# A change to a kernel

A Trainium2 kernel in raw Bass. Each change is traced through the code before it is run; then its result is given, and at the end why.

## The inputs

From the reference program:

~~~python
D_MODEL = 1024
BATCH = 1
SEQ = 256
DEPTH = 2
GRID_W = 64
CTX_LEN = 256
HEAD_DIM = 64
MIX_W = D_MODEL
Q_BLOCK = 128
ROPE_THETA = 10000.0
DIFF_HEADS = MIX_W // 2 // (2 * HEAD_DIM)
DIFF_QK = DIFF_HEADS * 2 * HEAD_DIM
DIFF_V = DIFF_HEADS * 2 * HEAD_DIM
GQA_HEADS = MIX_W // 2 // HEAD_DIM
GQA_KV_HEADS = max(1, GQA_HEADS // 4)
GQA_GROUP = GQA_HEADS // GQA_KV_HEADS
GQA_Q = GQA_HEADS * HEAD_DIM
GQA_KV_W = GQA_KV_HEADS * HEAD_DIM
AB_Q = DIFF_QK + GQA_Q
AB_KV = DIFF_QK + DIFF_V + 2 * GQA_KV_W
AB_OUT = DIFF_V + GQA_Q
WINDOW = 128
WIN_HEADS = MIX_W // 2 // HEAD_DIM
WIN_KV_HEADS = max(1, WIN_HEADS // 4)
WIN_GROUP = WIN_HEADS // WIN_KV_HEADS
WIN_Q = WIN_HEADS * HEAD_DIM
WIN_KV_W = WIN_KV_HEADS * HEAD_DIM
NA_HEADS = MIX_W // 2 // HEAD_DIM
NA_W = NA_HEADS * HEAD_DIM
NA_ROWS_MAX = 8
NA_COLS = 16
CD_Q = WIN_Q + NA_W
CD_KV = 2 * WIN_KV_W + 2 * NA_W
CD_OUT = WIN_Q + NA_W
N_GROUPS = 4
EXPERTS_PER_GROUP = 8
TOP_K_IN_GROUP = 2
MOE_BLOCK = 128
def setup_inputs(seed=0):
    out = dict(first_inputs(seed))
    for name, value in second_inputs(seed + 1).items():
        if name != "x":
            out[name + "_2"] = value
    return out
def setup_inputs(seed=0):
    import zlib
    import numpy as np
    out = dict(_drawn_inputs(seed))
    spreads = {}
    factors = {'mod_b': 5.454,
     'diff_lambda': 7.594,
     'diff_subln_g': 52.28,
     'gqa_qk_g': 63.425,
     'cd_w_out': 4.265,
     'win_sink': 40.815,
     'na_rpb': 51.881,
     'moe_b_group': 64.0,
     'moe_b_router': 54.472,
     'attn_sinks_2': 8.0}
    for name, (base, spread) in spreads.items():
        noise = np.random.default_rng([zlib.crc32(name.encode()), seed]).standard_normal(out[name].shape)
        drawn = base * np.exp(spread * noise) if base else spread * noise
        out[name] = jnp.asarray(drawn.astype(out[name].dtype))
    for name, factor in factors.items():
        out[name] = (out[name] * factor).astype(out[name].dtype)
    return out
~~~

## The kernel

This version passes the check below. Parts that the changes do not touch are left out, as marked.

~~~python
from contextlib import ExitStack
import numpy as np
import concourse.bass as bass
from concourse import mybir
ALU = mybir.AluOpType
ACT = mybir.ActivationFunctionType
AX = mybir.AxisListType
F32 = mybir.dt.float32
I32 = mybir.dt.int32
U32 = mybir.dt.uint32
P = 128
D = 1024
KC = D // P
TS = 256
HD = 64
DEPTH = 2
NE = 32
CAP = 64
FH = 512
RING = 6
NBLK = 48
FFN = 2816
FC = FFN // P
ALPHA = (2.0 * DEPTH) ** 0.25
SCALE = HD ** -0.5
# ... lines 26 to 29 left out
    parts, at = [], 0
# ... lines 31 to 66 left out
def program(nc, A, out):
    stack = ExitStack()
    with stack:
# ... lines 70 to 93 left out
        sinks = sb("sinks", [P, 24])
        convw = sb("convw", [P, DEPTH, 3, 4])
        bgr = sb("bgr", [P, 36])
        neglam = sb("neglam", [P, 4])
        small = sb("small", [P, 64])
# ... lines 99 to 104 left out
        PS = stack.enter_context(nc.psum_tensor("PS", [P, 8, 512], F32))
# ... lines 106 to 110 left out
        def CR(name, n):
            return C(name).rearrange("p (t k) -> p t k", t=n)
        ident = C("ident")
        def carve(at, *shape):
            n = int(np.prod(shape))
            v = W[:, at:at + n]
            names = "abcd"[:len(shape)]
            if len(shape) > 1:
                v = v.rearrange(f"p ({' '.join(names)}) -> p {' '.join(names)}",
                                **{names[i]: shape[i] for i in range(len(shape) - 1)})
            return v
        tiles = []
        def cols(name, w, n0, n=512):
            tiles.append((name, lambda r, n=n: r[:, 0:KC * n].rearrange("p (c n) -> p c n", c=KC),
                          w[:, n0:n0 + n].rearrange("(c p) n -> p c n", p=P)))
# ... lines 126 to 132 left out
        for l in range(DEPTH):
# ... lines 134 to 139 left out
            else:
                for n0, n in ((0, 512), (512, 512), (1024, 256), (1280, 512), (1792, 512)):
                    cols("in1", w_in, n0, n)
            cols(f"out{l}", w_o, 0)
            cols(f"out{l}", w_o, 512)
# ... lines 145 to 156 stand in the diff
            for j in range(6):
                n = min(512, FFN - 512 * j)
                cols(f"ffn_gate_{l}", A["w_ffn_gate_2"][l], 512 * j, n)
                cols(f"ffn_up_{l}", A["w_ffn_up_2"][l], 512 * j, n)
# ... lines 161 to 174 left out
        class Chain:
            def __init__(self, eng, name):
                self.eng, self.sem, self.n = eng, sem(name), 0
            def __call__(self, ins):
                self.n += 1
                ins.then_inc(self.sem, 1)
# ... lines 181 to 188 left out
        def end_stage(eng, name):
            stage_count[name] = stage_count.get(name, 0) + 1
            eng.drain().then_inc(sem("stage_ended"), 1)
            eng.wait_ge(sem("stage_ended"), 4 * stage_count[name])
# ... lines 193 to 207 left out
        def proj_list(l):
            L = []
            def feat(tile, m, dst, n, rms=None, rope=False):
                L.append(dict(tile=tile, kind="f", m=m, dst=dst, n=n, rms=rms, rope=rope))
            def toks(tile, c0, n, dst, nt=4):
                for t in range(nt):
                    L.append(dict(tile=tile, kind="t", c0=c0, n=n, tt=t, dst=dst[:, t, 0:n], rms=None, rope=False))
# ... lines 215 to 235 left out
        PROJ = [proj_list(0), proj_list(1)]
        qa2 = carve(0, 4, TS)
        qc2 = carve(1024, 4, TS)
        kc2 = carve(2048, 4, TS)
        kd2 = carve(3072, 2, TS)
        kraw2 = carve(3584, TS)
        va2 = carve(3840, 2, P)
        vc2 = carve(4096, 2, 512)
        bh2 = carve(5120, 4, TS)
        bb2 = carve(6144, 4, TS)
        bc2 = carve(7168, 4, TS)
# ... lines 247 to 272 stand in the diff
        def halves(k):
            return slice(HD * k, HD * k + HD)
        def units_of(stage):
            U = []
            if stage == "att0":
                for t in range(4):
# ... lines 279 to 285 left out
                    for hq in range(8):
                        i = hq % 2
                        kv = hq // 4
# ... lines 289 to 292 left out
            elif stage == "att1":
                for t in range(2):
                    for hq in range(8):
                        i, kv = hq % 2, hq // 4
                        U.append(dict(comps=[(q1T[halves(i), hq // 2, t * P:t * P + P], kT[halves(i), 4 + kv, :])],
                                      n=512, mask=(CR("near", 2)[:, t, :], TS, 1.0), sink=sinks[:, hq:hq + 1],
                                      diff=False, pb=HD * i, dv=HD,
                                      v=[VS[:, kc, kv * HD:kv * HD + HD] for kc in range(4)],
                                      out=o1T[halves(i), hq // 2, t * P:t * P + P]))
                    for hn in range(8):
                        i = hn % 2
                        U.append(dict(comps=[(q1T[halves(i), 4 + hn // 2, t * P:t * P + P], kT[halves(i), hn // 2, :])],
                                      n=512, mask=(rpbT[:, t, hn, :], TS, 1.0), sink=None,
# ... lines 306 to 338 stand in the diff
            return b[:, :, c, :] if T == 512 else b[:, 0, c, :]
        X = dict(xrow=carve(0, 4, D), xe=carve(4096, KC, CAP), hid=carve(4608, 512), sil=carve(5120, 512),
                 hidT=carve(5632, 4, CAP), ysb=carve(5888, 2, 512), sel=carve(6912, 4, CAP),
                 y1=carve(7680, 2, D), y2=carve(9728, 2, D), tz=carve(11776, 2, 512))
        rb = 12800
        R = {}
# ... lines 345 to 353 left out
        def proj_total(L):
            nr, np_ = sum(e["rms"] is not None for e in L), sum(e["rope"] for e in L)
            return dict(mm=len(L), evacuated=len(L), squared=nr, stat=nr, root=nr, normed=nr, rotated=np_, roped=np_)
        def att_total(s):
            u, j = len(UNITS[s]), len(comp_unit[s])
            return dict(scores=j, max=j, exp=j, probs=u, transposed=u, turned=u, pv=u, out=u)
# ... lines 360 to 373 stand in the diff
        def sig(tag, what):
            return sem(f"{family[tag]}_{what}")
        def at(tag, what, v):
            base = 0
            for t, totals in FAMILIES[family[tag]]:
                if t == tag:
                    return sig(tag, what), base + v
                base += totals[what]
        @block.tensor
        def _(pe):
            taken = [0]
            def take(name):
                seq = taken[0]
                assert tiles[seq][0] == name, (tiles[seq][0], name)
                assert len(used) == seq
                g, slot, n, _ = slot_of(seq)
                pe.wait_ge(loaded(g, slot), 16 * n)
                taken[0] += 1
                return tiles[seq][1](ring[:, slot, :])
            def release(s, v):
                used.append((s, v))
# ... lines 395 to 406 left out
            def project(tag, L, tile_name, x, wide):
                n_rms = n_rope = 0
                w, cur = None, -1
# ... lines 410 to 429 left out
                for g, e in enumerate(L):
                    if e["tile"] != cur:
                        w, cur = take(tile_name), e["tile"]
# ... lines 433 to 456 left out
            def attention(stage):
                U, cu = UNITS[stage], comp_unit[stage]
                for i in range(len(U) + 3):
# ... lines 460 to 477 left out
                    if 0 <= i - 3 < len(U):
                        v = i - 3
                        u = U[v]
                        pe.wait_ge(*at(stage, "turned", v + 1))
                        if v >= NO[stage]:
                            pe.wait_ge(*at(stage, "out", v - NO[stage] + 1))
# ... lines 484 to 487 left out
                        mm.then_inc(sig(stage, "pv"), 1)
# ... lines 489 to 498 left out
            def out_proj(tag, tile_name, T, x):
                for g in range(KC):
                    if g % 4 == 0:
                        w = take(tile_name)
                    for c in range(KC):
                        mm = pe.matmul(PS[:, g, 0:T], w[:, c, (g % 4) * P:(g % 4) * P + P], x[:, c, 0:T],
                                       start=(c == 0), stop=(c == KC - 1))
# ... lines 506 to 511 stand in the diff
                    if c == 0:
                        pe.wait_ge(*at(tag, "z", per_chunk(c + 7)))
                    o = PS[:, 0, 0:T].rearrange("p (s t) -> p s t", s=2) if T == 512 else PS[:, 0, 0:T]
                    mm = pe.matmul(o, C("mean_d"), hv(T, c), start=(c == 0), stop=(c == KC - 1))
                mm.then_inc(sig(tag, "mean"), 1)
                for c in range(KC):
# ... lines 518 to 520 left out
                    mm.then_inc(sig(tag, "var"), 1)
# ... lines 522 to 618 left out
            project("proj1", PROJ[1], "in1", a, True)
            attention("att1")
            out_proj("mix1", "out1", TS, o1T)
# ... lines 622 to 651 stand in the diff
                g = 0
                for j in range(6):
                    nm = min(4, FC - 4 * j)
                    for part, nm_ in ((0, f"ffn_gate_{l}"), (1, f"ffn_up_{l}")):
                        w = take(nm_)
                        for m in range(nm):
# ... lines 658 to 660 left out
                            if j and part == 1:
                                pe.wait_ge(*at(tag, "hid", k - 3))
                            for c in range(KC):
                                mm = pe.matmul(PS[:, 4 * part + m, 0:TS], w[:, c, m * P:m * P + P], h[:, 0, c, :],
                                               start=(c == 0), stop=(c == KC - 1))
# ... lines 666 to 677 stand in the diff
                    release(sem(f"down_{l}"), j + 1)
                norm(f"down_{l}", TS, lambda c: KC)
            assert taken[0] == len(tiles)
        @block.scalar
        def _(act):
# ... lines 683 to 690 left out
            act.dma_start(small[:, 0:16], A["cT"]).then_inc(sem("c_loaded"), 16)
# ... lines 692 to 701 left out
            act.activation(neglam[:, 1:3], neglam[:, 1:3], ACT.Exp).then_inc(sem("lam_exp"), 1)
            end_stage(act, "act")
            def project(tag, L, dup, rpb=False):
# ... lines 705 to 744 left out
            def attention(stage):
                U, cu = UNITS[stage], comp_unit[stage]
                B = att_bufs(ATT)
                for i in range(len(U) + 3):
                    if i < len(U):
                        u = U[i]
                        for j in range(u["j0"], u["j1"]):
                            act.wait_ge(*at(stage, "max", j + 1))
                            if j >= 4:
                                act.wait_ge(*at(stage, "transposed", cu[j - 4] + 1))
                            src = B["Sm"][:, j % 2, 0:u["n"]] if u["mask"] else PS[:, j % 4, 0:u["n"]]
                            if u["sink"] is not None:
                                act.activation(small[:, 24 + j % 8:25 + j % 8], u["sink"], ACT.Exp,
                                               bias=small[:, 8 + j % 8:9 + j % 8])
                            act.activation(B["Pm"][:, j % 4, 0:u["n"]], src, ACT.Exp, bias=small[:, 8 + j % 8:9 + j % 8],
                                           scale=SCALE, accum_out=small[:, 16 + j % 8:17 + j % 8])\
                               .then_inc(sig(stage, "exp"), 1)
                    if 0 <= i - 2 < len(U):
                        v = i - 2
                        act.wait_ge(*at(stage, "transposed", v + 1))
                        if v >= 2:
                            act.wait_ge(*at(stage, "pv", v - 1))
                        act.activation(B["PT"][:, v % 2, 0:U[v]["n"]], PS[:, 4 + v % 2, 0:U[v]["n"]], ACT.Copy)\
                           .then_inc(sig(stage, "turned"), 1)
                    if 0 <= i - 3 < len(U):
                        v = i - 3
                        u = U[v]
                        act.wait_ge(*at(stage, "pv", v + 1))
# ... lines 773 to 778 stand in the diff
                for m in range(4):
                    act.wait_ge(sem("subln_stat"), m + 1)
                    act.activation(carve(2048 + m * 512, 512), PS[:, m, :], ACT.Sqrt, bias=C("eps_rms"))\
                       .then_inc(sem("subln_root"), 1)
                end_stage(act, "act")
            def gated(tag, l, T):
                for g in range(KC):
# ... lines 786 to 788 left out
                    for s in range(T // TS):
                        ins = act.activation(carve(13824 + (g % 2) * 512 + s * TS, TS), PS[:, g, s * TS:s * TS + TS],
                                             ACT.Copy, scale=mods[:, l, 2 * KC + g, s:s + 1])
                    ins.then_inc(sig(tag, "gated"), 1)
            def norm(tag, T, gain, bias, extra=None):
                for c in range(KC):
# ... lines 795 to 800 left out
                    act.activation(o, hv(T, c), ACT.Square).then_inc(sig(tag, "squared"), 1)
# ... lines 802 to 809 left out
            def moe(l):
# ... lines 811 to 832 left out
                with engine_loop(act, 0, pairs) as i:
                    for s in range(2):
# ... lines 835 to 837 left out
                        with engine_loop(act, 0, n) as k:
# ... lines 839 to 850 left out
                            act.activation(X["ysb"][:, s, :], PS[:, 6 + s, :], ACT.Copy).then_inc(sem(f"y_copied{l}"), 1)
                            act.wait_ge(sem(f"y_copied{l}"), j2)
                            act.sem_inc(sem("act_step"), 1)
                            for h2 in range(2):
                                act.dma_start(Yd[bass.ds(b0 * CAP + k * CAP, CAP), h2 * 512:h2 * 512 + 512],
                                              X["ysb"][h2 * CAP:h2 * CAP + CAP, s, :]).then_inc(sem(f"y_stored{l}_{s}"), 16)
                for s in range(2):
                    total = act.value_load(sub_i[0:1, 4, 2 + s:3 + s], min_val=2, max_val=NBLK + 1)
                    act.wait_ge(sem(f"y_stored{l}_{s}"), total * 32)
# ... lines 860 to 869 left out
            project("proj1", PROJ[1], (kraw, kT[:, 4:6, :], 512), rpb=True)
            attention("att1")
            gated("mix1", 1, TS)
# ... lines 873 to 888 stand in the diff
                    j, m = divmod(k, 4)
                    act.wait_ge(*at(tag, "mm", 8 * j + m + 1))
# ... lines 891 to 897 stand in the diff
        @block.vector
        def _(dve):
            link = Chain(dve, "dve_link")
            dve.wait_ge(sem("params"), 16 * 15)
            lv = carve(0, 4, HD)
            link(dve.tensor_tensor(carve(256, 2, HD), lv[:, 0:4:2, :], lv[:, 1:4:2, :], ALU.mult))
            dve.tensor_reduce(neglam[:, 1:3], carve(256, 2, HD), AX.X, ALU.add).then_inc(sem("lam_dot"), 1)
# ... lines 905 to 924 left out
            def project(tag, L):
                n_rms = n_rope = 0
                for g, e in enumerate(L):
                    if e["rms"] is not None:
                        dve.wait_ge(*at(tag, "root", n_rms + 1))
                        link(dve.reciprocal(rs_b[:, n_rms % 2, :], rs_b[:, n_rms % 2, :]))
                        dve.scalar_tensor_tensor(out=e["dst"], in0=e["dst"], scalar=qkg[:, e["rms"]:e["rms"] + 1],
                                                 in1=rs_b[:, n_rms % 2, :], op0=ALU.mult, op1=ALU.mult)\
                           .then_inc(sig(tag, "normed"), 1)
                        n_rms += 1
                    if e["rope"]:
                        d = e["dst"][:, 0:TS]
                        b = rp_b[:, n_rope % 2, :]
                        dve.wait_ge(*at(tag, "rotated", n_rope + 1))
                        dve.tensor_tensor(b, PS[:, 6 + n_rope % 2, 0:TS], C("sin"), ALU.mult)
                        link(dve.tensor_tensor(d, d, C("cos"), ALU.mult))
                        dve.tensor_tensor(d, d, b, ALU.add).then_inc(sig(tag, "roped"), 1)
                        n_rope += 1
            def attention(stage):
                U = UNITS[stage]
                B = att_bufs(ATT)
                S8 = lambda base, j: small[:, base + j % 8:base + j % 8 + 1]
                for i in range(len(U) + 1):
# ... lines 948 to 963 left out
                    if i >= 1:
                        pu = U[i - 1]
                        for j in range(pu["j0"], pu["j1"]):
                            dve.wait_ge(*at(stage, "exp", j + 1))
# ... lines 968 to 970 left out
                    if i < len(U):
                        link.wait(got_max)
                        for j in range(u["j0"], u["j1"]):
                            if u["sink"] is not None:
                                link(dve.tensor_scalar(S8(0, j), S8(0, j), SCALE, u["sink"], ALU.mult, ALU.max))
                                dve.tensor_scalar(S8(8, j), S8(0, j), -1.0, None, ALU.mult).then_inc(sig(stage, "max"), 1)
                            else:
                                dve.tensor_scalar(S8(8, j), S8(0, j), -SCALE, None, ALU.mult).then_inc(sig(stage, "max"), 1)
                    if i >= 1:
# ... lines 980 to 982 left out
                        if not pu["diff"]:
                            dve.tensor_scalar(p, p, S8(32, j), None, ALU.mult).then_inc(sig(stage, "probs"), 1)
                        else:
# ... lines 986 to 988 left out
                            dve.scalar_tensor_tensor(out=p, in0=B["Pm"][:, (j + 1) % 4, 0:n], scalar=S8(40, j + 1), in1=p,
                                                     op0=ALU.mult, op1=ALU.add).then_inc(sig(stage, "probs"), 1)
# ... lines 991 to 996 stand in the diff
                    r = carve(2048 + m * 512, 512)
                    link(dve.reciprocal(r, r))
# ... lines 999 to 1002 left out
            def residual(tag, T, gated):
                for g in range(KC):
# ... lines 1005 to 1012 left out
                    dve.scalar_tensor_tensor(out=hv(T, g), in0=hv(T, g), scalar=ALPHA, in1=o, op0=ALU.mult, op1=ALU.add)\
                       .then_inc(sig(tag, "z"), 1)
            def norm(tag, T):
# ... lines 1016 to 1019 left out
                for c in range(KC):
                    dve.tensor_tensor(hv(T, c), hv(T, c), o, ALU.subtract).then_inc(sig(tag, "centred"), 1)
# ... lines 1022 to 1028 left out
            def moe(l):
                T = 512 if l == 0 else TS
                nt = T // P
                L, f, A3 = R["L"][:, 0:nt], R["f"], R["A"]
# ... lines 1033 to 1154 left out
                for tt in range(nt):
                    ins = place_second(tt)
                ins.then_inc(sem(f"selected{l}"), 1)
                pairs = dve.value_load(np_i[0:1, 0:1], min_val=1, max_val=NE // 2)
                with engine_loop(dve, 0, pairs) as i:
                    for s in range(2):
                        n = dve.value_load(sub_i[0:1, 0, bass.ds(i * 2 + s, 1)], min_val=1, max_val=8)
                        b0 = dve.value_load(sub_i[0:1, 1, bass.ds(i * 2 + s, 1)], min_val=0, max_val=NBLK - 1)
                        with engine_loop(dve, 0, n) as k:
# ... lines 1164 to 1171 left out
                            for tt in range(nt):
                                ins = place_first(0, tt)
# ... lines 1174 to 1176 left out
                            for tt in range(nt):
                                ins = place_second(tt)
# ... lines 1179 to 1181 left out
                            dve.tensor_tensor(X["hid"][0:CAP, :], X["sil"][CAP:P, :], PS[CAP:P, 3, :], ALU.mult)\
# ... lines 1183 to 1188 left out
                for tt in range(nt):
# ... lines 1190 to 1194 left out
                    for hf in range(2):
# ... lines 1196 to 1203 left out
                        dve.scalar_tensor_tensor(out=hh, in0=hh, scalar=ALPHA, in1=tz, op0=ALU.mult, op1=ALU.add)\
                           .then_inc(sig(f"moe{l}", "z"), 1)
# ... lines 1206 to 1223 left out
            end_stage(dve, "dve")
            attention("att1")
            residual("mix1", TS, True)
            norm("mix1", TS)
            modulate(1, 3, TS, "mix1")
# ... lines 1229 to 1259 stand in the diff
                tag = f"ffn_{l}"
                for k in range(FC):
                    j, m = divmod(k, 4)
                    nm = min(4, FC - 4 * j)
# ... lines 1264 to 1270 stand in the diff
                                             op0=ALU.mult, op1=ALU.add).then_inc(sig(f"down_{l}", "z"), 1)
                norm(f"down_{l}", TS)
                end_stage(dve, "dve")
        @block.gpsimd
        def _(pool):
            link = Chain(pool, "pool_link")
            def idle(n):
                for _ in range(n):
                    end_stage(pool, "pool")
# ... lines 1280 to 1299 left out
            pool.memset(carve(0, 2 * D), 0.0).then_inc(sem("zero_rows"), 1)
            pool.wait_ge(sem("zero_rows"), 1)
            for b in range(NBLK * CAP // 256):
                pool.dma_start(Yd[b * 256:b * 256 + 256, :].rearrange("(p r) n -> p (r n)", p=P), carve(0, 2 * D))\
                    .then_inc(sem("blocks_zeroed"), 16)
            pool.wait_ge(sem("blocks_zeroed"), 16 * (NBLK * CAP // 256))
            idle(1)
# ... lines 1307 to 1313 stand in the diff
                g, slot, n, k = slot_of(seq)
                name, view, src = tiles[seq]
                sp.dma_start(view(ring[:, slot, :]), src).then_inc(loaded(g, slot), 16)
            def expert(l, s, e, r0):
                for k, w in enumerate(("moe_w1", "moe_w3", "moe_w2")):
# ... lines 1319 to 1393 left out
~~~

## The check

Each version is built for the chip and then run in the instruction-level simulator with its race detector on. The run must end, and the outputs must be finite and agree with the reference within bounds. A version can fail by a data race, a semaphore race, a deadlock, NaN or inf, wrong values, a read of memory that it has not written, or a refusal by the build. The simulator fills memory that was never written with NaN and refuses most reads of bytes that still belong to an earlier tile.

## Change 1, to the kernel above

~~~diff
--- before.py
+++ after.py
@@ -145,12 +145,12 @@
             seg_start.append(len(tiles))
         for l in range(DEPTH):
             w = A["w_in_2"][l]
-            for n0, n in ((0, 512), (512, 256), (768, 512), (1280, 512), (1792, 512),
-                          (2304, 512), (2816, 512), (3328, 512)):
-                cols(f"in2_{l}", w, n0, n)
-            for b, br in enumerate("abc"):
-                cols(f"gate2_{l}", w, 3840 + D * b)
-                cols(f"gate2_{l}", w, 3840 + D * b + 512)
+            for n0, n in ((0, 512), (512, 256), (2304, 512), (2816, 512), (3328, 512),
+                          (768, 512), (1280, 512), (1792, 512)):
+                cols(f"front_{l}", w, n0, n)
+            for j in range(6):
+                cols(f"front_{l}", w, 3840 + 512 * j)
+            for br in "abc":
                 rows(f"branch2_{l}", A[f"w_branch_{br}_2"][l], 0)
             cols(f"out2_{l}", A["w_out_2"][l], 0)
             cols(f"out2_{l}", A["w_out_2"][l], 512)
@@ -247,26 +247,63 @@
         cv2 = carve(8192, 4, TS)
         ya2 = carve(9216, 4, TS)
         yc2 = carve(10240, 4, TS)
-        G2 = carve(0, 8, TS)
-        M2 = carve(2048, 8, TS)
-        mt2 = carve(11776, 2, TS)
+        G2 = [a[:, 0], a[:, 1], h[:, 1]]
+        M2 = carve(0, 8, TS)
+        mt2 = carve(11264, 2, TS)
         hid2 = carve(0, FC, TS)
         sg2 = carve(6144, 4, TS)
-        def proj2_list():
+        def front_list():
             L = []
-            for t0, dst in ((0, qa2),):
-                for m in range(4):
-                    L.append(dict(tile=t0, kind="f", m=m, dst=dst[:, m, :], n=TS, rms=None, rope=False))
-            L.append(dict(tile=1, kind="f", m=0, dst=kraw2, n=TS, rms=None, rope=False))
-            for t in range(2):
-                L.append(dict(tile=1, kind="t", c0=P, n=P, tt=t, dst=va2[:, t, :], rms=None, rope=False))
-            for t0, dst in ((2, bh2), (3, bb2), (4, bc2), (5, qc2), (6, kc2)):
-                for m in range(4):
-                    L.append(dict(tile=t0, kind="f", m=m, dst=dst[:, m, :], n=TS, rms=None, rope=False))
-            for t in range(2):
-                L.append(dict(tile=7, kind="t", c0=0, n=512, tt=t, dst=vc2[:, t, :], rms=None, rope=False))
+            def feat(tile, dst, count=4):
+                for m in range(count):
+                    L.append(dict(tile=tile, kind="f", c0=m * P, dst=dst[:, m, :]))
+            def toks(tile, c0, n, dst):
+                for t in range(2):
+                    L.append(dict(tile=tile, kind="t", c0=c0, n=n, tt=t, dst=dst[:, t, :]))
+            feat(0, qa2)
+            L.append(dict(tile=1, kind="f", c0=0, dst=kraw2))
+            toks(1, P, P, va2)
+            feat(2, qc2)
+            feat(3, kc2)
+            toks(4, 0, 512, vc2)
+            feat(5, bh2)
+            feat(6, bb2)
+            feat(7, bc2)
+            for j in range(6):
+                feat(8 + j, G2[j // 2][:, 4 * (j % 2):4 * (j % 2) + 4, :])
             return L
-        PROJ2 = proj2_list()
+        FRONT = front_list()
+        LEAD = 7
+        SLOTS = len(FRONT) - LEAD
+        S_PS, T_PS, V_PS, D_PS = (0, 1), (2, 3), (4, 5), (6, 7)
+        Sm2 = carve(11776, 2, 2, TS)
+        PT2 = carve(12800, 2, 512)
+        def pairs_of(l):
+            U = []
+            slope = [2.0 ** (-8.0 * (i + 1.0) / 16) for i in range(16)]
+            for kind in "ac":
+                for t in range(2):
+                    n = P * (t + 1)
+                    for m in range(4):
+                        U.append(dict(
+                            t=t, m=m, n=n, sink=kind == "a",
+                            q=[(qa2 if kind == "a" else qc2)[HD * i:HD * i + HD, m, t * P:t * P + P] for i in range(2)],
+                            k=[kd2[HD * i:HD * i + HD, m // 2, 0:n] if kind == "a" else kc2[HD * i:HD * i + HD, m, 0:n]
+                               for i in range(2)],
+                            mask=CR("swa" if kind == "a" else "causal", 2)[:, t, 0:n],
+                            slope=[slope[(0 if kind == "a" else 8) + 2 * m + i] / SCALE for i in range(2)],
+                            v=[[va2[:, kc, m // 2 * HD:m // 2 * HD + HD] if kind == "a"
+                                else vc2[:, kc, (2 * m + i) * HD:(2 * m + i) * HD + HD] for kc in range(n // P)]
+                               for i in range(2)],
+                            sinks=sinks[:, 8 + 8 * l + 2 * m:10 + 8 * l + 2 * m],
+                            out=(ya2 if kind == "a" else yc2)[:, m, t * P:t * P + P]))
+            return U
+        PAIRS = [pairs_of(l) for l in range(DEPTH)]
+        NP_ = len(PAIRS[0])
+        score_at = {(5 * u) // 2: u for u in range(NP_)}
+        turn_at = {d + 2: u for d, u in score_at.items()}
+        value_at = {d + 4: u for d, u in score_at.items()}
+        assert max(value_at) < SLOTS
         ATT = TMP
         def att_bufs(at):
             return dict(Sm=carve(at, 2, 512), Pm=carve(at + 1024, 4, 512)[:, :, :], PT=carve(at + 3072, 2, 512))
@@ -306,33 +343,14 @@
                                       diff=False, pb=HD * i, dv=HD,
                                       v=[V[:, kc, hn * HD:hn * HD + HD] for kc in range(4)],
                                       out=o1T[halves(i), 4 + hn // 2, t * P:t * P + P]))
-            else:
-                l = int(stage[-1])
-                slope = [2.0 ** (-8.0 * (i + 1.0) / 16) for i in range(16)]
-                for t in range(2):
-                    n = P * (t + 1)
-                    for hq in range(8):
-                        i, kv = hq % 2, hq // 4
-                        U.append(dict(comps=[(qa2[halves(i), hq // 2, t * P:t * P + P], kd2[halves(i), kv, 0:n])],
-                                      n=n, mask=(CR("swa", 2)[:, t, 0:n], n, slope[hq] / SCALE),
-                                      sink=sinks[:, 8 + 8 * l + hq:9 + 8 * l + hq], diff=False, pb=HD * i, dv=HD,
-                                      v=[va2[:, kc, kv * HD:kv * HD + HD] for kc in range(n // P)],
-                                      out=ya2[halves(i), hq // 2, t * P:t * P + P]))
-                    for hc in range(8):
-                        i = hc % 2
-                        U.append(dict(comps=[(qc2[halves(i), hc // 2, t * P:t * P + P], kc2[halves(i), hc // 2, 0:n])],
-                                      n=n, mask=(CR("causal", 2)[:, t, 0:n], n, slope[8 + hc] / SCALE),
-                                      sink=None, diff=False, pb=HD * i, dv=HD,
-                                      v=[vc2[:, kc, hc * HD:hc * HD + HD] for kc in range(n // P)],
-                                      out=yc2[halves(i), hc // 2, t * P:t * P + P]))
             j = 0
             for u in U:
                 u["j0"] = j
                 j += len(u["comps"])
                 u["j1"] = j
             return U
-        UNITS = {s: units_of(s) for s in ("att0", "att1", "att2_0", "att2_1")}
-        NO = dict(att0=1, att1=2, att2_0=2, att2_1=2)
+        UNITS = {s: units_of(s) for s in ("att0", "att1")}
+        NO = dict(att0=1, att1=2)
         comp_unit = {s: [u for u, x in enumerate(UNITS[s]) for _ in x["comps"]] for s in UNITS}
         def hv(T, c, buf=None):
             b = h if buf is None else buf
@@ -360,14 +378,16 @@
         NORM = dict(mean=1, squared=KC, var=KC, std=1, centred=KC, scaled=KC, normed=KC)
         MIX = dict(NORM, mm=KC, gated=KC, z=KC)
         FAMILIES = {
-            "projection": [("proj0", proj_total(PROJ[0])), ("proj1", proj_total(PROJ[1])),
-                           ("proj2_0", proj_total(PROJ2)), ("proj2_1", proj_total(PROJ2))],
-            "attention": [(s, att_total(s)) for s in ("att0", "att1", "att2_0", "att2_1")],
+            "projection": [("proj0", proj_total(PROJ[0])), ("proj1", proj_total(PROJ[1]))],
+            "attention": [(s, att_total(s)) for s in ("att0", "att1")],
+            "front": [(f"front_{l}", dict(mm=len(FRONT), evacuated=len(FRONT), doubled=1, scores=NP_, shifted=NP_, masked=NP_,
+                                          exp=NP_, probs=NP_, turned=NP_, weights=NP_, pv=NP_, out=NP_, convolved=4))
+                      for l in range(DEPTH)],
             "norm": [("mix0", MIX), ("moe0", dict(NORM, mm=0, gated=0, z=8)), ("mix1", MIX),
                      ("moe1", dict(NORM, mm=0, gated=0, z=4)),
                      ("mix2_0", dict(MIX, gated=0)), ("down_0", dict(NORM, mm=0, gated=0, z=KC)),
                      ("mix2_1", dict(MIX, gated=0)), ("down_1", dict(NORM, mm=0, gated=0, z=KC))],
-            "branch": [(f"branch_{l}", dict(mm=48, gates=24, merged=24)) for l in range(DEPTH)],
+            "branch": [(f"branch_{l}", dict(mm=24, gates=3, merged=24)) for l in range(DEPTH)],
             "ffn": [(f"ffn_{l}", dict(mm=2 * FC, silu=FC, hid=FC)) for l in range(DEPTH)],
         }
         family = {tag: f for f, L in FAMILIES.items() for tag, _ in L}
@@ -506,6 +526,66 @@
                     mm.then_inc(sig(tag, "mm"), 1)
                     if g % 4 == 3:
                         release(*at(tag, "mm", g + 1))
+            def front(l):
+                tag, U = f"front_{l}", PAIRS[l]
+                w, cur = None, -1
+                def dense(g):
+                    nonlocal w, cur
+                    e = FRONT[g]
+                    if e["tile"] != cur:
+                        w, cur = take(tag), e["tile"]
+                    if g >= 2:
+                        pe.wait_ge(*at(tag, "evacuated", g - 1))
+                    for c in range(KC):
+                        if e["kind"] == "f":
+                            mm = pe.matmul(PS[:, D_PS[g % 2], 0:TS], w[:, c, e["c0"]:e["c0"] + P], h[:, 0, c, :],
+                                           start=(c == 0), stop=(c == KC - 1))
+                        else:
+                            mm = pe.matmul(PS[:, D_PS[g % 2], 0:e["n"]], h[:, 0, c, e["tt"] * P:e["tt"] * P + P],
+                                           w[:, c, e["c0"]:e["c0"] + e["n"]], start=(c == 0), stop=(c == KC - 1))
+                    mm.then_inc(sig(tag, "mm"), 1)
+                    if g + 1 == len(FRONT) or FRONT[g + 1]["tile"] != cur:
+                        release(*at(tag, "mm", g + 1))
+                for g in range(LEAD):
+                    dense(g)
+                for d in range(SLOTS):
+                    dense(LEAD + d)
+                    if d in score_at:
+                        v = score_at[d]
+                        u = U[v]
+                        if v == 0:
+                            pe.wait_ge(*at(tag, "doubled", 1))
+                        if v == 8:
+                            pe.wait_ge(*at(tag, "evacuated", LEAD + 10))
+                        if v:
+                            pe.wait_ge(*at(tag, "shifted", v))
+                        for i in range(2):
+                            mm = pe.matmul(PS[:, S_PS[i], 0:u["n"]], u["q"][i], u["k"][i], start=True, stop=True)
+                        mm.then_inc(sig(tag, "scores"), 1)
+                    if d in turn_at:
+                        v = turn_at[d]
+                        n = U[v]["n"]
+                        pe.wait_ge(*at(tag, "probs", v + 1))
+                        if v >= 2:
+                            pe.wait_ge(*at(tag, "weights", v - 1))
+                        for i in range(2):
+                            for kc in range(n // P):
+                                mm = pe.transpose(PS[:, T_PS[v % 2], i * n + kc * P:i * n + kc * P + P],
+                                                  Sm2[:, v % 2, i, kc * P:kc * P + P], ident)
+                        mm.then_inc(sig(tag, "turned"), 1)
+                    if d in value_at:
+                        v = value_at[d]
+                        u = U[v]
+                        n = u["n"]
+                        pe.wait_ge(*at(tag, "weights", v + 1))
+                        if v >= 2:
+                            pe.wait_ge(*at(tag, "out", v - 1))
+                        for kc in range(n // P):
+                            for i in range(2):
+                                mm = pe.matmul(PS[HD * i:HD * i + HD, V_PS[v % 2], 0:P], u["v"][i][kc],
+                                               PT2[:, v % 2, i * n + kc * P:i * n + kc * P + P],
+                                               start=(kc == 0), stop=(kc == n // P - 1), skip_group_check=True)
+                        mm.then_inc(sig(tag, "pv"), 1)
             def norm(tag, T, per_chunk):
                 for c in range(KC):
                     pe.wait_ge(*at(tag, "z", per_chunk(c)))
@@ -622,30 +702,26 @@
             norm("mix1", TS, lambda c: KC)
             moe(1)
             for l in range(DEPTH):
-                project(f"proj2_{l}", PROJ2, f"in2_{l}", h, False)
-                attention(f"att2_{l}")
+                front(l)
                 tag = f"branch_{l}"
                 for b, y in enumerate((ya2, cv2, yc2)):
-                    for part in range(2):
-                        for m in range(KC):
-                            if part == 0 and m % 4 == 0:
-                                w = take(f"gate2_{l}")
-                            if part == 1 and m == 0:
-                                w = take(f"branch2_{l}")
-                            g = (2 * b + part) * KC + m
-                            if part == 0 and b:
-                                pe.wait_ge(*at(tag, "merged", (b - 1) * KC + m + 1))
-                            if part == 1:
-                                pe.wait_ge(*at(tag, "gates", b * KC + m + 1))
-                            n = KC if part == 0 else 4
-                            for c in range(n):
-                                lhs = w[:, c, (m % 4) * P:(m % 4) * P + P] if part == 0 else w[:, c, m * P:m * P + P]
-                                rhs = h[:, 0, c, :] if part == 0 else y[:, c, :]
-                                mm = pe.matmul(PS[:, m, 0:TS], lhs, rhs, start=(c == 0), stop=(c == n - 1))
-                            mm.then_inc(sig(tag, "mm"), 1)
-                            if (part == 0 and m % 4 == 3) or (part == 1 and m == 7):
-                                release(*at(tag, "mm", g + 1))
-                end_stage(pe, "pe")
+                    if b == 1:
+                        pe.wait_ge(*at(f"front_{l}", "convolved", 4))
+                    w = take(f"branch2_{l}")
+                    for m in range(KC):
+                        if b:
+                            pe.wait_ge(*at(tag, "merged", (b - 1) * KC + m + 1))
+                        elif m in T_PS:
+                            pe.wait_ge(*at(f"front_{l}", "weights", NP_))
+                        elif m in V_PS:
+                            pe.wait_ge(*at(f"front_{l}", "out", NP_))
+                        elif m in D_PS:
+                            pe.wait_ge(*at(f"front_{l}", "evacuated", len(FRONT)))
+                        for c in range(4):
+                            mm = pe.matmul(PS[:, m, 0:TS], w[:, c, m * P:m * P + P], y[:, c, :], start=(c == 0), stop=(c == 3))
+                        mm.then_inc(sig(tag, "mm"), 1)
+                    release(*at(tag, "mm", b * KC + KC))
+                pe.wait_ge(*at(tag, "merged", 3 * KC))
                 out_proj(f"mix2_{l}", f"out2_{l}", TS, M2)
                 norm(f"mix2_{l}", TS, lambda c: KC)
                 tag = f"ffn_{l}"
@@ -666,12 +742,15 @@
                             mm.then_inc(sig(tag, "mm"), 1)
                             g += 1
                         release(*at(tag, "mm", g))
-                end_stage(pe, "pe")
                 for j in range(6):
                     nk = min(4, FC - 4 * j)
                     w = take(f"ffn_down_{l}")
                     for c in range(nk):
-                        for m in range(KC):
+                        if j == 0 and c == 0:
+                            pe.wait_ge(*at(tag, "hid", FC - 2))
+                        for m in (2, 3, 6, 7, 0, 1, 4, 5):
+                            if j == 0 and c == 0 and m == 0:
+                                pe.wait_ge(*at(tag, "hid", FC))
                             mm = pe.matmul(PS[:, m, 0:TS], w[:, c, m * P:m * P + P], hid2[:, 4 * j + c, :],
                                            start=(j == 0 and c == 0), stop=(4 * j + c == FC - 1))
                     mm.then_inc(sem(f"down_{l}"), 1)
@@ -773,6 +852,47 @@
                         act.activation(u["out"], PS[u["pb"]:u["pb"] + u["dv"], 6 + v % NO[stage], 0:P], ACT.Copy)\
                            .then_inc(sig(stage, "out"), 1)
                 end_stage(act, "act")
+            def front(l):
+                tag, U = f"front_{l}", PAIRS[l]
+                def evacuate(g):
+                    e = FRONT[g]
+                    act.wait_ge(*at(tag, "mm", g + 1))
+                    n = TS if e["kind"] == "f" else e["n"]
+                    act.activation(e["dst"], PS[:, D_PS[g % 2], 0:n], ACT.Copy).then_inc(sig(tag, "evacuated"), 1)
+                for g in range(LEAD):
+                    evacuate(g)
+                    if g == 4:
+                        act.wait_ge(*at(tag, "evacuated", 5))
+                        for kv in range(2):
+                            for i in range(2):
+                                ins = act.activation(kd2[halves(i), kv, :], kraw2[halves(kv), :], ACT.Copy)
+                        ins.then_inc(sig(tag, "doubled"), 1)
+                for d in range(SLOTS):
+                    evacuate(LEAD + d)
+                    if d in turn_at:
+                        v = turn_at[d]
+                        n = U[v]["n"]
+                        act.wait_ge(*at(tag, "turned", v + 1))
+                        if v >= 2:
+                            act.wait_ge(*at(tag, "pv", v - 1))
+                        act.activation(PT2[:, v % 2, 0:2 * n], PS[:, T_PS[v % 2], 0:2 * n], ACT.Copy)\
+                           .then_inc(sig(tag, "weights"), 1)
+                    if d in value_at:
+                        v = value_at[d]
+                        act.wait_ge(*at(tag, "pv", v + 1))
+                        act.activation(U[v]["out"], PS[:, V_PS[v % 2], 0:P], ACT.Copy).then_inc(sig(tag, "out"), 1)
+                    if d in score_at:
+                        v = score_at[d]
+                        u, b = U[v], 2 * (v % 2)
+                        n = u["n"]
+                        act.wait_ge(*at(tag, "masked", v + 1))
+                        if u["sink"]:
+                            act.activation(small[:, 24 + b:26 + b], small[:, 24 + b:26 + b], ACT.Exp)
+                        for i in range(2):
+                            p = Sm2[:, v % 2, i, 0:n]
+                            ins = act.activation(p, p, ACT.Exp, bias=small[:, 8 + b + i:9 + b + i], scale=SCALE,
+                                                 accum_out=small[:, 16 + b + i:17 + b + i])
+                        ins.then_inc(sig(tag, "exp"), 1)
             def subln():
                 for m in range(4):
                     act.activation(carve(m * 512, 512), oT[:, m, :], ACT.Square).then_inc(sem("subln_squared"), 1)
@@ -873,16 +993,10 @@
             norm("mix1", TS, lng[:, 2, :], lnb[:, 2, :])
             moe(1)
             for l in range(DEPTH):
-                project(f"proj2_{l}", PROJ2, (kraw2, kd2, TS))
-                attention(f"att2_{l}")
+                front(l)
                 tag = f"branch_{l}"
                 for b in range(3):
-                    for m in range(KC):
-                        act.wait_ge(*at(tag, "mm", 2 * b * KC + m + 1))
-                        if b:
-                            act.wait_ge(*at(tag, "merged", (b - 1) * KC + m + 1))
-                        act.activation(G2[:, m, :], PS[:, m, 0:TS], ACT.Sigmoid).then_inc(sig(tag, "gates"), 1)
-                end_stage(act, "act")
+                    act.activation(G2[b], G2[b], ACT.Sigmoid).then_inc(sig(tag, "gates"), 1)
                 norm(f"mix2_{l}", TS, lng2[:, 2 * l, :], lnb2[:, 2 * l, :])
                 tag = f"ffn_{l}"
                 for k in range(FC):
@@ -891,7 +1005,6 @@
                     if k >= 4:
                         act.wait_ge(*at(tag, "hid", k - 3))
                     act.activation(sg2[:, m, :], PS[:, m, 0:TS], ACT.Silu).then_inc(sig(tag, "silu"), 1)
-                end_stage(act, "act")
                 norm(f"down_{l}", TS, lng2[:, 2 * l + 1, :], lnb2[:, 2 * l + 1, :])
             act.dma_start(out, h[:, 0]).then_inc(sem("out_stored"), 16)
             act.wait_ge(sem("out_stored"), 16)
@@ -991,6 +1104,55 @@
                 if stage == "att0":
                     take_mods(1)
                 end_stage(dve, "dve")
+            def front(l):
+                tag, U = f"front_{l}", PAIRS[l]
+                def finish(v):
+                    u, b = U[v], 2 * (v % 2)
+                    dve.wait_ge(*at(tag, "exp", v + 1))
+                    total, inverse = small[:, 16 + b:18 + b], small[:, 32 + b:34 + b]
+                    if u["sink"]:
+                        link(dve.tensor_tensor(total, total, small[:, 24 + b:26 + b], ALU.add))
+                    link(dve.reciprocal(inverse, total))
+                    for i in range(2):
+                        p = Sm2[:, v % 2, i, 0:u["n"]]
+                        ins = dve.tensor_scalar(p, p, inverse[:, i:i + 1], None, ALU.mult)
+                    ins.then_inc(sig(tag, "probs"), 1)
+                for d in range(SLOTS + 1):
+                    if d in score_at:
+                        v = score_at[d]
+                        u, b = U[v], 2 * (v % 2)
+                        n = u["n"]
+                        dve.wait_ge(*at(tag, "scores", v + 1))
+                        if v >= 2:
+                            dve.wait_ge(*at(tag, "turned", v - 1))
+                        for i in range(2):
+                            ins = dve.scalar_tensor_tensor(out=Sm2[:, v % 2, i, 0:n], in0=u["mask"], scalar=u["slope"][i],
+                                                           in1=PS[:, S_PS[i], 0:n], op0=ALU.mult, op1=ALU.add)
+                        ins.then_inc(sig(tag, "shifted"), 1)
+                        dve.wait_ge(*at(tag, "shifted", v + 1))
+                        top, low = small[:, b:b + 2], small[:, 8 + b:10 + b]
+                        link(dve.tensor_reduce(top, Sm2[:, v % 2, :, 0:n], AX.X, ALU.max))
+                        if u["sink"]:
+                            link(dve.scalar_tensor_tensor(out=top, in0=top, scalar=SCALE, in1=u["sinks"],
+                                                          op0=ALU.mult, op1=ALU.max))
+                            dve.tensor_tensor(small[:, 24 + b:26 + b], u["sinks"], top, ALU.subtract)
+                            dve.tensor_scalar(low, top, -1.0, None, ALU.mult).then_inc(sig(tag, "masked"), 1)
+                        else:
+                            dve.tensor_scalar(low, top, -SCALE, None, ALU.mult).then_inc(sig(tag, "masked"), 1)
+                    if d - 1 in score_at:
+                        finish(score_at[d - 1])
+                    if 24 <= d < 28:
+                        m = d - 24
+                        if m == 0:
+                            dve.wait_ge(*at(tag, "evacuated", LEAD + 22))
+                        x, o = bc2[:, m, :], cv2[:, m, :]
+                        link(dve.tensor_tensor(x, x, bh2[:, m, :], ALU.mult))
+                        link(dve.tensor_scalar(o, x, convw[:, l, 2, m:m + 1], None, ALU.mult))
+                        link(dve.scalar_tensor_tensor(out=o[:, 1:TS], in0=x[:, 0:TS - 1], scalar=convw[:, l, 1, m:m + 1],
+                                                      in1=o[:, 1:TS], op0=ALU.mult, op1=ALU.add))
+                        link(dve.scalar_tensor_tensor(out=o[:, 2:TS], in0=x[:, 0:TS - 2], scalar=convw[:, l, 0, m:m + 1],
+                                                      in1=o[:, 2:TS], op0=ALU.mult, op1=ALU.add))
+                        dve.tensor_tensor(o, o, bb2[:, m, :], ALU.mult).then_inc(sig(tag, "convolved"), 1)
             def subln():
                 for m in range(4):
                     dve.wait_ge(sem("subln_root"), m + 1)
@@ -1229,31 +1391,19 @@
             end_stage(dve, "dve")
             moe(1)
             for l in range(DEPTH):
-                dve.wait_ge(*at(f"proj2_{l}", "evacuated", 19))
-                link(dve.tensor_tensor(bc2, bc2, bh2, ALU.mult))
-                for m in range(4):
-                    u, o = bc2[:, m, :], cv2[:, m, :]
-                    link(dve.tensor_scalar(o, u, convw[:, l, 2, m:m + 1], None, ALU.mult))
-                    link(dve.scalar_tensor_tensor(out=o[:, 1:TS], in0=u[:, 0:TS - 1], scalar=convw[:, l, 1, m:m + 1],
-                                                  in1=o[:, 1:TS], op0=ALU.mult, op1=ALU.add))
-                    link(dve.scalar_tensor_tensor(out=o[:, 2:TS], in0=u[:, 0:TS - 2], scalar=convw[:, l, 0, m:m + 1],
-                                                  in1=o[:, 2:TS], op0=ALU.mult, op1=ALU.add))
-                dve.tensor_tensor(cv2, cv2, bb2, ALU.mult)
-                end_stage(dve, "dve")
-                attention(f"att2_{l}")
+                front(l)
                 tag = f"branch_{l}"
                 for b in range(3):
+                    dve.wait_ge(*at(tag, "gates", b + 1))
                     for m in range(KC):
-                        dve.wait_ge(*at(tag, "gates", b * KC + m + 1))
-                        dve.wait_ge(*at(tag, "mm", (2 * b + 1) * KC + m + 1))
+                        dve.wait_ge(*at(tag, "mm", b * KC + m + 1))
                         if b == 0:
-                            dve.tensor_tensor(M2[:, m, :], G2[:, m, :], PS[:, m, 0:TS], ALU.mult)\
+                            dve.tensor_tensor(M2[:, m, :], G2[b][:, m, :], PS[:, m, 0:TS], ALU.mult)\
                                .then_inc(sig(tag, "merged"), 1)
                         else:
-                            link(dve.tensor_tensor(mt2[:, m % 2, :], G2[:, m, :], PS[:, m, 0:TS], ALU.mult))
+                            link(dve.tensor_tensor(mt2[:, m % 2, :], G2[b][:, m, :], PS[:, m, 0:TS], ALU.mult))
                             dve.tensor_tensor(M2[:, m, :], M2[:, m, :], mt2[:, m % 2, :], ALU.add)\
                                .then_inc(sig(tag, "merged"), 1)
-                end_stage(dve, "dve")
                 residual(f"mix2_{l}", TS, False)
                 norm(f"mix2_{l}", TS)
                 end_stage(dve, "dve")
@@ -1264,7 +1414,6 @@
                     dve.wait_ge(*at(tag, "silu", k + 1))
                     dve.wait_ge(*at(tag, "mm", 8 * j + nm + m + 1))
                     dve.tensor_tensor(hid2[:, k, :], sg2[:, m, :], PS[:, 4 + m, 0:TS], ALU.mult).then_inc(sig(tag, "hid"), 1)
-                end_stage(dve, "dve")
                 dve.wait_ge(sem(f"down_{l}"), 6)
                 for g in range(KC):
                     dve.scalar_tensor_tensor(out=h[:, 0, g, :], in0=h[:, 0, g, :], scalar=ALPHA, in1=PS[:, g, 0:TS],
@@ -1307,7 +1456,7 @@
             moe(0)
             idle(3)
             moe(1)
-            idle(2 * 6)
+            idle(2 * 2)
         @block.sync
         def _(sp):
             def load(seq):
~~~

### Trace

1. Hunks in order.
 - Tiles: `in2`/`gate2` become 14 `front_{l}` tiles, reordered, then 3 `branch2`.
 - Carves: `G2` becomes `[a[:, 0], a[:, 1], h[:, 1]]`, `M2` moves to 0, `mt2` to 11264; `FRONT`, `PAIRS`, slot tables, `Sm2`, `PT2` are added.
 - `units_of`, `UNITS`, `NO` lose att2. `FAMILIES` gains `front`; `branch` shrinks.
 - PE: `front`, a shorter branch loop, the down order (2,3,6,7,0,1,4,5) with `hid` waits; two `end_stage` go.
 - ACT: `front`, three whole-buffer sigmoids; `end_stage` calls go.
 - DVE: `front` with convolution; merge loop reindexed; `end_stage` calls go.
 - Pool: `idle(2 * 2)`.

2. Tiles. The order is 0 qa, 1 kraw/va, 2 qc (2304), 3 kc (2816), 4 vc (3328), 5 bh, 6 bb, 7 bc, 8..13 gates at 3840+512j. `front_list` uses the same indices, and gate j goes to `G2[j // 2]`, half j%2. Tile count per layer is still 8+6+3+2+12+6. `dense` releases when `FRONT[g + 1]["tile"] != cur` or at the end, so the assertion `len(used) == seq` holds at each take.

3. Groups: qa 0-3, kraw 4, va 5-6, qc 7-10, kc 11-14, vc 15-16, bh 17-20, bb 21-24, bc 25-28, gates 29-52. That is 53, so SLOTS = 46. `score_at` keys are 0,2,5,7,...,35,37; the last value slot is 41, so the assertion holds.

4. Memory. `M2` 0-2047 covers `qa2` and `qc2`. `mt2` is 11264-11775, `Sm2` 11776-12799, `PT2` 12800-13823, all above `yc2`, which ends at 11263. W already reaches beyond 13824 in `gated`. `M2` is first written after DVE waits for branch `mm`, later in PE order than every score matmul.

5. Does the slot schedule deadlock?
 - First trip: PE at d=0 runs group 7, waits `doubled` 1 and scores v=0. ACT gives `doubled` after its wait `evacuated` 5. DVE shifts and masks, ACT exponentiates in slot 0, DVE finishes at d=1, PE turns at d=2.
 - Middle: at d=20 (v=8) PE waits `evacuated` 17, groups 0..16, which covers qc, kc and vc. ACT reached group 16 in slot 9.
 - Group 7+d needs ACT slot d-2, whose earlier exponentials depend only on earlier PE slots.
 - Last: v=15 scores at 37, turns at 39, values at 41. DVE finishes it at 38.
 - Convolution at d=24 waits `evacuated` 29, ACT slot 21. No cycle appears.

6. PSUM banks. Scores for i=0 and i=1 start on partitions 0 and 64, different row tiles, and write separate banks 0 and 1. PE waits `shifted` v before reusing them. Banks 2/3 wait `weights` v-1, banks 4/5 `out` v-1, banks 6/7 `evacuated` g-1: each is the release of the previous user of that bank. In bank 4/5 the two open groups lie on partitions 0-63 and 64-127. The Trainium skill's PSUM page makes groups in different quadrants independent, so `start` for i=1 does not clear i=0.

7. SBUF sharing in attention. DVE overwrites `Sm2[v%2]` after `turned` v-1. ACT overwrites `PT2[v%2]` after `pv` v-1. For `small`, ACT's accumulator for v follows `masked` v+1, issued after DVE's linked `finish(v-2)`. The tensors match the old units: kv = m//2, slopes 2m+i, sinks up to column 24, vc columns (2m+i)*64. Sink algebra gives exp(sink - top) plus the sum, as before.

8. Branch. Banks 0 and 1 have no named wait for b=0. PE already waited `probs` 16 in the last turn, later on DVE than `shifted` 16, so they are free. `ya2` needs outs 0..7, and value 15 waited `out` 14. `cv2` waits `convolved` 4; `yc2` follows `out` 16, waited at m=4 of b=0. `pe.wait_ge(*at(tag, "merged", 3 * KC))` covers both `M2` and the banks before `out_proj`. DVE re-reads `M2[:, m]` through PE's `merged` wait and its own `mm` wait.

9. Down. In the last ffn trip j=5, nm=2, so banks 0,1,4,5 are in use by k=20,21. PE waits `hid` 20 before banks 2,3,6,7 (last k=18,19) and `hid` 22 before bank 0. `hid2[20..21]` is read only at j=5, after that. DVE waits `down` 6 before reading. This closes.

10. Stages. DVE keeps two printed `end_stage` calls per layer, and `idle(2 * 2)` matches them. The ends inside PE and ACT `norm` are left out; the old total of six agrees with one in each.

11. ACT reading its own results. `act.activation(e["dst"], PS[...], ACT.Copy).then_inc(sig(tag, "evacuated"), 1)` writes `G2`. Then comes `act.activation(G2[b], G2[b], ACT.Sigmoid)`. What separates the two?
 - The removed loop read PSUM after a wait on `mm`, so the dependency of ACT on ACT is new.
 - The last evacuation waits `mm` 53. PE's `dense(52)` waited `evacuated` 51, that is groups 0..50.
 - `G2[0]` is groups 29-36 and `G2[1]` is 37-44, both covered by that round trip. `G2[2]` is groups 45-52, of which 45-50 are covered.
 - Groups 51 and 52 write `h[:, 1]` chunks 6 and 7. After slot 43 ACT has no turn, value or score wait (last turn 39, value 41, score 37). No wait for `evacuated` 52 or 53, and no drain, precedes the sigmoid of `G2[2]`.

12. Does queue order close it? The same function waits on its own semaphore, `act.wait_ge(*at(tag, "evacuated", 5))`, before reading `kraw2`, and DVE links every such read. The Trainium skill's vector page says that the drain does not make a same-engine read-after-write safe, and gives a ScalarE accumulator case too. It also reports that one intervening op removed the stale reads on VectorE; here two long sigmoids intervene, so values would probably be right. That is a timing observation rather than an ordering edge. For ScalarE the skill states a strict FIFO and back-to-back overlap, not completion before the next start.

13. Remaining places. DVE's convolution reads only ACT outputs already counted by `evacuated` 29 and links its own steps. `residual` writes `h[:, 0]` after PE's dense reads. No further unordered pair was found.

14. Weighing. Deadlock, wrong values and illegal operands are not indicated. The one unordered access is the sigmoid of `h[:, 1]` chunks 6-7 against ACT's own copies of groups 51 and 52, present on every schedule. A detector that demands a semaphore for a same-engine read-after-write would be expected to report it first as a data race. The uncertainty is whether it accepts ScalarE's queue order across the two intervening instructions.

Verdict before the run: it fails with a data race (chance of passing: 32 in 100).

### Result

The version failed with a data race.

~~~text
RaceCondition: Single-core race (core 0)
READ(h) without proper synchronization with prior op WRITE(h) which is Activation instruction #850, but this READ is only synchronized with Activation instructions through #849.
Prior Instruction I-8282 : ACT Activation wait:S[front_mm]>=52 out=[dt.float32@h_set+3584:[[4096, 128], [1, 256]]] in=[dt.float32@PS_set+3584:[[4096, 128], [1, 256]], 0, 1, 0] func=ActivationFunctionType.Copy  update:S[front_evacuated]++1
Current Instruction I-8287 : ACT Activation out=[dt.float32@h_set+2048:[[4096, 128], [1, 2048]]] in=[dt.float32@h_set+2048:[[4096, 128], [1, 2048]], 0, 1, 0] func=ActivationFunctionType.Sigmoid  update:S[branch_gates]++1
~~~

## Trying a fix

Step 11 found this. I-8282, whose wait is front_mm>=52, evacuates group 51 into h_set+3584, chunk 6 of h[:, 1]; I-8287 is the sigmoid of G2[2] from h_set+2048. Activation #849 is group 50, the last one reached through PE; groups 51 and 52 need a counted wait.

~~~diff
--- before.py
+++ after.py
@@ -997,4 +997,6 @@
                 tag = f"branch_{l}"
                 for b in range(3):
+                    if b == 2:
+                        act.wait_ge(*at(f"front_{l}", "evacuated", len(FRONT)))
                     act.activation(G2[b], G2[b], ACT.Sigmoid).then_inc(sig(tag, "gates"), 1)
                 norm(f"mix2_{l}", TS, lng2[:, 2 * l, :], lnb2[:, 2 * l, :])
~~~

Before the third sigmoid, ACT waits for all 53 evacuations of its layer, all issued earlier on ACT, so groups 51 and 52 are ordered without a new cycle. The first two gate buffers keep the order through PE. What remains is a hidden fault past this point: the left-out norm may write scratch over M2 at its new offset, or the removed stage ends may expose another pair. Chance of passing: 77 in 100.

The patched version passed the check.

The run confirms that no second fault stops this version, so neither risk in the forecast showed, of which the first rested on a guess at left-out lines of `norm`; the patched version was not run on a chip. The patch cures the fault with one counted wait, placed only before the third sigmoid. It gives up starting that sigmoid before the last copies have finished; the first two stay free.

## Why change 1 failed

The rule comes from the message: a ScalarE read of ScalarE's own earlier write needs a synchronisation edge, and queue order supplies none. In the passing kernel the sigmoid read `PS[:, m, 0:TS]` after waiting on PE's `mm`, so no ACT-on-ACT read of the gates existed there.

Chip harm is unclear. The vector page cited in step 12 calls a same-engine read-after-write unsafe, yet one intervening op removed the staleness on VectorE. Here at least two instructions come between, so stale gates are possible in principle and were not shown.

The trace in hindsight. Steps 11 and 12 decided it, and their count of covered groups holds.

Two false statements. Step 14's "the two intervening instructions" holds for group 52 only; the reported pair, group 51, has three between: the group 52 copy and two sigmoids. Step 12's "DVE links every such read" is too wide: the `tensor_reduce` over `Sm2` is ordered by a wait on `shifted`, not by `link`.

The open doubt, whether the checker accepts ScalarE queue order, is settled: it does not. Step 10 rested on left-out lines of `norm`; the pass of the patched version supports its count.

To carry over. When a change makes an engine read a buffer that its own earlier instructions wrote, count which of those writes some semaphore wait or explicit drain covers, the last ones above all, because a two-deep round trip through another engine leaves the last two writes uncovered unless a later wait or an explicit drain reaches them.
